# A change to a kernel

A Trainium2 kernel in raw Bass. Each change is traced through the code before it is run; then its result is given, and at the end why.

## The inputs

From the reference program:

~~~python
D_MODEL = 1024
BATCH = 1
SEQ = 1024
DEPTH = 1
DEC_BATCH = 8
DEC_SEQ = 8
PAST_LEN = 8192
PAGE_SIZE = 128
N_META = 16
CHUNK = 64
CONV_W = 4
GDN_HEADS = 4
GDN_DK = 128
GDN_DV = 128
SSD_HEADS = 8
SSD_P = 64
SSD_N = 128
SSD_GROUPS = 2
GDN_QK = GDN_HEADS * GDN_DK
GDN_V = GDN_HEADS * GDN_DV
SSD_INNER = SSD_HEADS * SSD_P
SSD_BC = SSD_GROUPS * SSD_N
MIX_WIDTH = GDN_V + SSD_INNER
GDN_CONV_DIM = 2 * GDN_QK + GDN_V
SSD_CONV_DIM = SSD_INNER + 2 * SSD_BC
IN_DIM = GDN_CONV_DIM + GDN_V + 2 * GDN_HEADS + SSD_INNER + SSD_CONV_DIM + SSD_HEADS
N_EGROUPS = 4
E_PER_GROUP = 8
N_EXPERTS = N_EGROUPS * E_PER_GROUP
TOP_K = 2
D_EXPERT = D_MODEL // 2
MOE_BLOCK = 128
DEEPNORM_ALPHA = (2 * DEPTH) ** 0.25
DEEPNORM_BETA = (8 * DEPTH) ** -0.25
EPS = 1e-6
kernel_name = 'hymba_gdn_ssd_hmoe_step'
~~~

The reference program's inputs, by name, type and shape:

~~~text
x_prompt: float32 [1, 1024, 1024]
x_sample: float32 [8, 8, 1024]
state_gdn: float32 [1, 8, 4, 128, 128]
state_gdn_conv: float32 [1, 8, 3, 1536]
state_ssd: float32 [1, 8, 8, 64, 128]
state_ssd_conv: float32 [1, 8, 3, 1024]
meta_tokens: float32 [16, 1024]
w_in: float32 [1, 1024, 3600]
gdn_conv_w: float32 [1, 4, 1536]
gdn_a_log: float32 [1, 4]
gdn_dt_bias: float32 [1, 4]
gdn_norm_w: float32 [1, 128]
ssd_conv_w: float32 [1, 4, 1024]
ssd_conv_b: float32 [1, 1024]
ssd_a_log: float32 [1, 8]
ssd_dt_bias: float32 [1, 8]
ssd_d: float32 [1, 8]
ssd_norm_w: float32 [1, 512]
w_out: float32 [1, 1024, 1024]
ln1_g: float32 [1, 1024]
ln1_b: float32 [1, 1024]
router_g: float32 [1, 1024, 4]
router_e: float32 [1, 1024, 32]
w1: float32 [1, 32, 1024, 512]
w3: float32 [1, 32, 1024, 512]
w2: float32 [1, 32, 512, 1024]
ln2_g: float32 [1, 1024]
ln2_b: float32 [1, 1024]
~~~

## The kernel

This version passes the check below. Parts that the changes do not touch are left out, as marked.

~~~python
from contextlib import ExitStack
import numpy as np
import concourse.bass as bass
from concourse import mybir
F32 = mybir.dt.float32
I32 = mybir.dt.int32
ALU = mybir.AluOpType
ACT = mybir.ActivationFunctionType
AX = mybir.AxisListType.X
P = 128
D = 1024
KT = D // P
META, SEQ = 16, 1024
SB, SL = 8, 8
TP = META + SEQ
TS = SB * SL
T = TP + TS
C = 104
NT = TP // C
NTT = NT + 1
GH, DK = 4, 128
SH, SP_, SN, SG = 8, 64, 128, 2
NH = GH + SH
CT = 20
CW = 4
E, EG, EPG = 32, 4, 8
DE = 512
BLK = 128
NBMAX = (2 * T) // BLK + E
ALPHA = 2.0 ** 0.25
EPS = 1e-6
NS = 3
TN = T // NS
LEVELS = 7
SLEVELS = 3
# ... lines 36 to 45 stand in the diff
    out = [same & (k <= m), same & (k > m)]
    for level in range(LEVELS):
        b = 2 ** level
        out.append(same & (k // (2 * b) == m // (2 * b)) & (k // b % 2 == 0) & (m // b % 2 == 1))
    return np.stack(out, 1).astype(np.float32)
def constants():
    c = {}
    c["c_masks"] = masks(C, C)
    c["c_smasks"] = masks(TS, SL)
    c["c_ident"] = np.eye(P, dtype=np.float32)
    seq = np.arange(TS) // SL
    c["c_seqrow"] = np.broadcast_to((seq[None, None, :] == np.arange(SB)[None, :, None]), (P, SB, TS)).astype(np.float32)
    c["c_seqcol"] = (seq[:, None] == np.arange(SB)[None, :]).astype(np.float32)
    valid = np.ones((C, NTT), np.float32)
# ... lines 60 to 65 stand in the diff
    c["c_before"] = (k < m).astype(np.float32)
    return c
def program(nc, a):
    ctx = ExitStack()
    with ctx:
        sem_names = {}
        starts = {}
        def sem(*names):
            for n in names:
                sem_names[n] = nc.alloc_semaphore(name=n)
                starts[n] = START.get(n.rstrip("01"), START.get(n, 0))
# ... lines 77 to 85 left out
        S = sem_names
        def sb(name, shape, dt=F32):
            return ctx.enter_context(nc.sbuf_tensor("sb_" + name, shape, dt))
# ... lines 89 to 91 left out
        ones = sb("ones", [P, P])
        mhalf = sb("mhalf", [P, 32])
# ... lines 94 to 100 left out
        lnrow = sb("lnrow", [P, 2, D])
# ... lines 102 to 117 left out
        bank = [ctx.enter_context(nc.psum_tensor(f"bank{i}", [P, 512], F32)) for i in range(8)]
        PE, DVE = nc.tensor, nc.vector
        def bc(ap, *shape):
            return ap.unsqueeze(len(shape) - 1).broadcast_to(list(shape))
        def bc1(ap, *shape):
            return ap.unsqueeze(1).broadcast_to(list(shape))
        A = Arena()
# ... lines 125 to 141 left out
        sem("p_const", "p_x", "p_tap", "p_ones", "h_mm", "h_cp", "h_v", "h_a", "h_gam")
        for r in range(NW):
            sem(*[f"{n}{r}" for n in ("p_w", "p_mm", "p_raw", "p_conv", "p_exp", "p_one", "p_rec", "p_silu", "p_store", "p_state", "p_past")])
# ... lines 145 to 149 left out
        with nc.Block() as block:
            @block.sync
            def _(sp_):
# ... lines 153 to 163 left out
                sp_.dma_start(lnrow[:], a["ln_rows"][:, 0:2, :]).then_inc(S["p_const"], 16)
                def load(j, r):
                    sp_.wait_ge(S[f"p_mm{r}"], j + 1)
                    sp_.dma_start(wring[r], a["w_conv"][bass.ds(NW * j + r, 1)].rearrange("c p k m -> (c p) k m")).then_inc(S[f"p_w{r}"], 16)
                def store(j, r):
                    n = NW * j + r
                    sp_.wait_ge(S[f"p_raw{r}"], j + 2)
                    sp_.dma_start(a["o_pconv"][:, bass.ds(n, 1), :].rearrange("p c s -> p (c s)"), raw[r][:, TP:PADT]).then_inc(S[f"p_state{r}"], 16)
                    sp_.dma_start(a["o_sconv"][:, bass.ds(n, 1), :, :].rearrange("p c b s -> p (c b) s"), sample_part(raw[r], SL, CW - 1)).then_inc(S[f"p_state{r}"], 16)
                    sp_.wait_ge(S[f"p_silu{r}"], j + 1)
                    sp_.dma_start(a["d_conv"][:, :, bass.ds(n, 1), :].rearrange("t p c n -> p (t c) n"),
                                  acc[r][:, 0:TP].rearrange("p (t n) -> p t n", n=C)).then_inc(S[f"p_store{r}"], 16)
                    sp_.dma_start(a["d_sconv"][:, bass.ds(n, 1), :].rearrange("p c n -> p (c n)"), acc[r][:, TP:T]).then_inc(S[f"p_store{r}"], 16)
# ... lines 177 to 189 left out
            def _(act):
                for k in range(KT):
                    act.dma_start(xT[:, k, :], a["xT"][:, k, :]).then_inc(S["p_x"], 16)
                act.wait_ge(S["h_mm"], 1)
                act.activation(sm[:], bank[7][0:C, 0:NTT * 16].rearrange("p (t c) -> p t c", c=16), ACT.Copy).then_inc(S["h_cp"], 1)
                act.wait_ge(S["h_v"], 2)
                act.activation(sp[1], sp[1], ACT.Exp, scale=-1.0).then_inc(S["h_a"], 1)
                act.activation(coef[:, :, BETA:BETA + GH], sm[:, :, 0:GH], ACT.Exp, scale=-1.0).then_inc(S["h_a"], 1)
                act.activation(sp[3], halog.unsqueeze(1).broadcast_to([P, NTT, NH])[0:C], ACT.Exp).then_inc(S["h_a"], 1)
                act.wait_ge(S["h_v"], 3)
                act.activation(sp[2], sp[4], ACT.Ln).then_inc(S["h_a"], 1)
                act.wait_ge(S["h_gam"], 1)
                act.activation(coef[:, 0:NT, EGAM:EGAM + NH], bank[0][0:C, 0:NT * NH].rearrange("p (t c) -> p t c", c=NH), ACT.Exp).then_inc(S["h_a"], 1)
                act.activation(coef[:, 0:NT, EREV:EREV + NH], bank[1][0:C, 0:NT * NH].rearrange("p (t c) -> p t c", c=NH), ACT.Exp).then_inc(S["h_a"], 1)
                act.activation(gend[:], bank[2][:, 0:NT * NH].rearrange("p (t c) -> p t c", c=NH), ACT.Exp).then_inc(S["h_a"], 1)
                act.activation(coef[0:TS, NT, EGAM:EGAM + NH], bank[3][0:TS, 0:NH], ACT.Exp).then_inc(S["h_a"], 1)
                act.activation(coef[0:TS, NT, EREV:EREV + NH], bank[4][0:TS, 0:NH], ACT.Exp).then_inc(S["h_a"], 1)
                act.activation(sgend[:], bank[5][:, 0:SB * NH].rearrange("p (t c) -> p t c", c=NH), ACT.Exp).then_inc(S["h_a"], 1)
                with act.Fori(0, CT // NW) as j:
                    for r in range(NW):
                        act.wait_ge(S[f"p_mm{r}"], j + 2)
                        act.wait_ge(S[f"p_past{r}"], j + 1)
                        b0 = 3 * r
                        done = CW - 1
                        act.activation(raw[r][:, done:done + TN], bank[b0][:, 0:TN], ACT.Copy)
                        act.activation(raw[r][:, done + TN:done + 2 * TN], bank[b0 + 1][:, 0:TN], ACT.Copy)
                        act.activation(raw[r][:, done + 2 * TN:PADT], bank[b0 + 2][:, 0:TP - 2 * TN], ACT.Copy)
                        act.activation(sample_part(raw[r], CW - 1, SL), bank[b0 + 2][:, TP - 2 * TN:TN].rearrange("p (b s) -> p b s", b=SB), ACT.Copy).then_inc(S[f"p_raw{r}"], 1)
                        act.wait_ge(S[f"p_conv{r}"], j + 1)
                        act.activation(eneg[r], acc[r], ACT.Exp, scale=-1.0).then_inc(S[f"p_exp{r}"], 1)
            @block.tensor
            def _(pe):
                pe.wait_ge(S["p_const"], 16 * 12)
                pe.wait_ge(S["p_x"], 16 * KT)
                pe.wait_ge(S["p_ones"], 2)
                for t in range(NTT):
                    n = C if t < NT else TS
                    for k in range(KT):
                        last = pe.matmul(bank[7][0:n, 16 * t:16 * t + 16], xT[:, k, C * t:C * t + n], wsm[:, k, :],
                                         start=(k == 0), stop=(k == KT - 1))
                last.then_inc(S["h_mm"], 1)
                pe.wait_ge(S["h_v"], 6)
                g10 = gdec[:, 0:NT, :].rearrange("p t c -> p (t c)")
                pe.matmul(bank[0][0:C, 0:NT * NH], mask[:, INC, :], g10, start=True, stop=True)
                pe.matmul(bank[1][0:C, 0:NT * NH], mask[:, GT, :], g10, start=True, stop=True)
                pe.matmul(bank[2][:, 0:NT * NH], ones[0:C, :], g10, start=True, stop=True)
                pe.matmul(bank[3][0:TS, 0:NH], smask[:, INC, :], gdec[0:TS, NT, :], start=True, stop=True)
                pe.matmul(bank[4][0:TS, 0:NH], smask[:, GT, :], gdec[0:TS, NT, :], start=True, stop=True)
                pe.matmul(bank[5][:, 0:SB * NH], ones[0:TS, :], sgm.rearrange("p b c -> p (b c)"), start=True, stop=True).then_inc(S["h_gam"], 1)
                pe.wait_ge(S["h_a"], 10)
                with pe.Fori(0, CT // NW) as j:
                    for r in range(NW):
                        pe.wait_ge(S[f"p_w{r}"], 16 * j + 16)
                        pe.wait_ge(S[f"p_raw{r}"], j + 1)
                        for s in range(NS):
                            for k in range(KT):
                                last = pe.matmul(bank[3 * r + s][:, 0:TN], wring[r][:, k, :], xT[:, k, TN * s:TN * s + TN],
                                                 start=(k == 0), stop=(k == KT - 1))
                        last.then_inc(S[f"p_mm{r}"], 1)
# ... lines 249 to 317 left out
        A = Arena()
# ... lines 319 to 348 left out
        at = A(C, GH, C)
        bt = [A(C, GH, C) for _ in range(2)]
        qkm = A(C, GH, C)
        cbd = A(C, SH, C)
        th = A(C, 2, 512)
# ... lines 354 to 368 left out
        rstd = A(C, 4)
        x1 = A(C, D)
        x1T = mixT
        zero = A(P, P)
# ... lines 373 to 380 left out
        sem("z_st", "m_const", "m_zero", "l_cv", "l_xt", "l_xr", "x1_st", "lv_bt", "lv_y", "lv_ysb", "lv_z", "lv_x", "s_misc")
# ... lines 382 to 577 left out
        def tile_vector(e, i, n1, sample):
# ... lines 579 to 605 left out
            e.tensor_scalar(rs[0:n], rs[0:n], EPS, None, ALU.add).then_inc(S["rse"], 1)
            e.wait_ge(S["rp"], n1)
            e.tensor_tensor(kh, k2, bc(rp[0:n, 0:4], n, GH, DK), ALU.mult).then_inc(S["khat"], 1)
            e.wait_ge(S["khat"], n1)
            e.tensor_tensor(kb[0:n], kh, bc(cf[0:n, BETA:BETA + GH], n, GH, DK), ALU.mult).then_inc(S["kb"], 1)
# ... lines 611 to 615 left out
            last.then_inc(S["cbd"], 1)
            e.wait_ge(S["kkqk_ps"], n1 + 1)
            e.tensor_tensor(at[0:n, :, 0:n], bank[4][0:n, 0:GH * n].rearrange("p (h n) -> p h n", n=n), dm[0:n, 0:GH, 0:n], ALU.mult).then_inc(S["at"], 1)
            e.tensor_tensor(qkm[0:n, :, 0:n], bank[5][0:n, 0:GH * n].rearrange("p (h n) -> p h n", n=n), dm[0:n, 0:GH, 0:n], ALU.mult).then_inc(S["qkm"], 1)
            e.wait_ge(S["at"], n1 + 1)
            e.tensor_tensor(bt[0][0:n, :, 0:n], at[0:n, :, 0:n], bc1(mk[0:n, LV, 0:n], n, GH, n), ALU.mult).then_inc(S["a0"], 1)
# ... lines 622 to 649 left out
            e.tensor_tensor(o3, bank[6][0:n, :].rearrange("p (h d) -> p h d", h=GH), bc(cf[0:n, EGAM:EGAM + GH], n, GH, DK), ALU.mult).then_inc(S["o1"], 1)
# ... lines 651 to 660 left out
            e.tensor_tensor(y3, bank[2][0:n, :].rearrange("p (h d) -> p h d", h=SH), bc(cf[0:n, EGAM + GH:EGAM + NH], n, SH, SP_), ALU.mult).then_inc(S["y1"], 1)
# ... lines 662 to 687 left out
            e.tensor_scalar(os_[0:n, 4:6], os_[0:n, 4:6], 1.0 / (4 * 256), EPS, ALU.mult, ALU.add).then_inc(S["osm"], 1)
            e.wait_ge(S["opw"], n1)
            e.scalar_tensor_tensor(op_[0:n, 0:4], op_[0:n, 0:4], 0.5 * DK ** -0.5, rp[0:n, 4:8], ALU.mult, ALU.mult)
            e.tensor_scalar(op_[0:n, 4:6], op_[0:n, 4:6], 0.5, None, ALU.mult).then_inc(S["of"], 1)
            e.wait_ge(S["of"], n1)
            e.tensor_tensor(o3, o3, bc(op_[0:n, 0:4], n, GH, DK), ALU.mult).then_inc(S["on"], 1)
            yg = y[0:n].rearrange("p (g d) -> p g d", g=SG)
            e.tensor_tensor(yg, yg, bc(op_[0:n, 4:6], n, SG, 256), ALU.mult).then_inc(S["s_misc"], 1)
# ... lines 696 to 710 left out
            e.bn_aggr(mv[0:n], st6[0:n].rearrange("p a b -> p (a b)")).then_inc(S["mv"], 1)
            e.wait_ge(S["mv"], n1)
            e.tensor_scalar(rstd[0:n, 0:1], mv[0:n, 1:2], EPS, None, ALU.add).then_inc(S["mve"], 1)
# ... lines 714 to 720 stand in the diff
                e.tensor_scalar(rlog[0:n, NT, :], bank[3][0:n, 0:EG + E], 1.0, None, ALU.mult).then_inc(S["rlog"], 1)
            else:
                e.tensor_scalar(rlog[:, bass.ds(i, 1), :].rearrange("p t c -> p (t c)"), bank[3][0:n, 0:EG + E], 1.0, None, ALU.mult).then_inc(S["rlog"], 1)
        def tile_gpsimd(e, i, n1, sample):
# ... lines 725 to 727 left out
            e.wait_ge(S["d_ps"], i + 1)
            e.tensor_tensor(gm[0:n, :, 0:n], bc1(mk[0:n, INC, 0:n], n, NH, n), bc(cg[0:n], n, NH, n), ALU.mult).then_inc(S["gm"], 1)
            e.wait_ge(S["rse"], n1)
            e.tensor_tensor(rp[0:n], rs[0:n], mhalf[0:n, 0:8], ALU.pow).then_inc(S["rp"], 1)
# ... lines 732 to 735 left out
            e.tensor_tensor(xdt[0:n], x3, bc(cf[0:n, DT:DT + SH], n, SH, SP_), ALU.mult).then_inc(S["xdt"], 1)
            e.tensor_tensor(xdte[0:n], x3, bc(cf[0:n, DTE:DTE + SH], n, SH, SP_), ALU.mult).then_inc(S["xdte"], 1)
            e.wait_ge(S["dexp"], n1)
            e.tensor_tensor(dm[0:n, :, 0:n], dm[0:n, :, 0:n], bc1(mk[0:n, INC, 0:n], n, NH, n), ALU.mult).then_inc(S["dm"], 1)
            e.wait_ge(S["khat"], n1)
            e.tensor_tensor(kgn[0:n], khat[0:n], bc(cf[0:n, NBEG:NBEG + GH], n, GH, DK), ALU.mult).then_inc(S["kgn"], 1)
            e.tensor_tensor(kd[0:n], khat[0:n], bc(cf[0:n, EREV:EREV + GH], n, GH, DK), ALU.mult).then_inc(S["kd"], 1)
            e.wait_ge(S["at"], n1 + 1)
            for l in range(1, nl + 1):
# ... lines 745 to 750 left out
                e.tensor_tensor(bt[l % 2][0:n, :, 0:n], at[0:n, :, 0:n], bc1(mk[0:n, LV + l, 0:n], n, GH, n), ALU.mult).then_inc(S["lv_bt"], 1)
            if not sample:
                e.wait_ge(S["qs_ps"], n1 + 1)
                e.wait_ge(S["u_ps"], n1)
                e.tensor_tensor(St, St, bc(ge[:, 0:GH], P, GH, DK), ALU.mult).then_inc(S["sdec"], 1)
            e.wait_ge(S["xdte"], n1 + 1)
            e.tensor_tensor(x3, x3, bc(srow[0:n], n, SH, SP_), ALU.mult).then_inc(S["y3"], 1)
            e.wait_ge(S["sz"], n1)
            e.tensor_tensor(sz[0:n, 0, :], sz[0:n, 0, :], hrow[0:n, 0, :], ALU.mult).then_inc(S["sza"], 1)
            if not sample:
                e.wait_ge(S["ys_ps"], n1 + 1)
                e.tensor_tensor(Ht.rearrange("p (h d) -> p h d", h=SH), Ht.rearrange("p (h d) -> p h d", h=SH), bc(ge[:, GH:NH], P, SH, SP_), ALU.mult).then_inc(S["hdec"], 1)
# ... lines 763 to 765 left out
            e.tensor_tensor(op_[0:n, 0:6], os_[0:n, 0:6], mhalf[0:n, 0:6], ALU.pow).then_inc(S["opw"], 1)
            e.wait_ge(S["s_misc"], 4 * n1)
            e.tensor_tensor(mixed[0:n, 1, :], y[0:n], hrow[0:n, 1, :], ALU.mult).then_inc(S["mixb"], 1)
# ... lines 769 to 775 stand in the diff
        Ss = A(P, SB, GH, DK)
        um = [t[0:TS, 0:SB * DK].rearrange("p (b d) -> p b d", b=SB) for t in (gm.rearrange("p h n -> p (h n)"), x1)]
        xm = cv.rearrange("p c n -> p (c n)")[0:TS, 0:SB * 256].rearrange("p (b d) -> p b d", b=SB)
        cmk = A(P, SG, SB, TS)
# ... lines 780 to 846 left out
                    last = e.tensor_tensor(d, d, bank[4 if s == 0 else 7][:].rearrange("p (b d) -> p b d", b=2), ALU.add)
                last.then_inc(S["sh_new"], 1)
        def sample_gpsimd(e, n1, n):
# ... lines 850 to 856 stand in the diff
                if h == 0:
                    e.wait_ge(S["qs_ps"], n1 + 1)
                    e.wait_ge(S["u_ps"], n1)
                    for b in range(SB):
                        last = e.tensor_tensor(Ss[:, b], Ss[:, b], bc(sgend[:, b, 0:GH], P, GH, DK), ALU.mult)
                    last.then_inc(S["ss_dec"], 1)
            for g in range(SG):
                if g:
                    e.wait_ge(S["sh_ps"], 2)
                e.tensor_tensor(xm, bc1(xdte[0:n, 4 * g:4 * g + 4, :].rearrange("p h d -> p (h d)"), n, SB, 256), bc(seqcol[:], n, SB, 256), ALU.mult).then_inc(S["sh_xm"], 1)
# ... lines 867 to 873 left out
        with nc.Block() as block:
            @block.sync
            def _(e):
                for k in range(KT):
# ... lines 878 to 880 left out
                e.dma_start(srow, a["ssd_d"]).then_inc(S["m_const"], 16)
                for k in range(KT):
# ... lines 883 to 891 stand in the diff
                    e.dma_start(cv, a["d_conv"][bass.ds(i, 1)].rearrange("t p c n -> (t p) c n")).then_inc(S["l_cv"], 16)
                    e.wait_ge(S["z_ps"], i + 1)
                    e.dma_start(xTs, a["xT"][:, :, bass.ds(i * C, C)]).then_inc(S["l_xt"], 16)
                    e.wait_ge(S["xg"], i + 1)
# ... lines 896 to 901 stand in the diff
                e.dma_start(cv[:, :, 0:TS], a["d_sconv"]).then_inc(S["l_cv"], 16)
                e.wait_ge(S["z_ps"], NT + 1)
                e.dma_start(xTs[:, :, 0:TS], a["xT"][:, :, TP:T]).then_inc(S["l_xt"], 16)
                e.wait_ge(S["xg"], NT + 1)
                e.dma_start(res[0:TS], a["xr"][TP:T, :]).then_inc(S["l_xr"], 16)
# ... lines 907 to 909 left out
                e.dma_start(a["o_pssd"], Ht).then_inc(S["p_out"], 16)
                e.wait_ge(S["z_ps"], NT + 2)
# ... lines 912 to 924 stand in the diff
                e.wait_ge(S["m_zero"], 1)
                with e.Fori(0, NT) as i:
                    n1 = e.snap(i + 1)
                    tile_tensor(e, i, n1, False)
                tile_tensor(e, NT, NT + 1, True)
            @block.scalar
            def _(e):
                with e.Fori(0, NT) as i:
                    n1 = e.snap(i + 1)
                    tile_scalar(e, i, n1, False)
                tile_scalar(e, NT, NT + 1, True)
            @block.vector
            def _(e):
                e.memset(zero, 0.0)
                e.memset(St, 0.0)
                e.memset(Ht, 0.0).then_inc(S["m_zero"], 1)
                e.wait_ge(S["m_const"], 16 * (2 * KT + 3))
                e.wait_ge(S["m_zero"], 1)
                with e.Fori(0, NT) as i:
                    n1 = e.snap(i + 1)
                    tile_vector(e, i, n1, False)
                e.wait_ge(S["gm"], NT + 1)
                e.wait_ge(S["l_cv"], 16 * NTT)
                for g in range(SG):
                    last = e.tensor_tensor(cmk[:, g], bc1(cv[:, 18 + g, 0:TS], P, SB, TS), seqrow[:], ALU.mult)
                last.then_inc(S["ss_cm"], 1)
                tile_vector(e, NT, NT + 1, True)
            @block.gpsimd
            def _(e):
                e.wait_ge(S["m_const"], 16 * (2 * KT + 3))
                with e.Fori(0, NT) as i:
                    n1 = e.snap(i + 1)
                    tile_gpsimd(e, i, n1, False)
                tile_gpsimd(e, NT, NT + 1, True)
# ... lines 959 to 965 stand in the diff
        s3 = [A(C, NTT, EPG) for _ in range(6)]
        g4 = [A(C, NTT, EG) for _ in range(4)]
        col = [A(C, NTT) for _ in range(10)]
        el = A(C, NTT, E)
        oh32 = [A(C, NTT, E) for _ in range(3)]
        tot = [A(P, NTT, E) for _ in range(3)]
        row = [A(P, E) for _ in range(5)]
        cmp_ = A(1, NBMAX, E)
        bexp = A(1, NBMAX)
# ... lines 975 to 977 left out
        rowi = sb("rowi", [P, E], I32)
        pint = sb("pint", [C, 2 * NTT], I32)
# ... lines 980 to 985 stand in the diff
            return t.rearrange("p t (g e) -> p t g e", g=EG)
        begin()
        with nc.Block() as block:
# ... lines 989 to 995 stand in the diff
                e.wait_ge(S["r_sub"], 1)
                e.activation(g4[1], g4[1], ACT.Exp).then_inc(S["r_exp"], 1)
                e.wait_ge(S["r_sub"], 2)
# ... lines 999 to 1012 stand in the diff
                done = [0]
                def step(ins):
                    done[0] += 1
                    ins.then_inc(S["r_v"], 1)
                    e.wait_ge(S["r_v"], done[0])
                def first_max(out, x, n, width, m, work):
                    step(e.tensor_reduce(m, x, AX, ALU.max))
                    step(e.tensor_tensor(work, x, bc(m, C, NTT, width), ALU.is_equal))
                    step(e.tensor_tensor(work, work, bc1(desc[:, 0:width], C, NTT, width), ALU.mult))
# ... lines 1022 to 1028 stand in the diff
                e.tensor_tensor(g4[0], g4[0], bc(valid, C, NTT, EG), ALU.mult).then_inc(S["r_sub"], 1)
                e.wait_ge(S["r_exp"], 1)
                e.wait_ge(S["r_sub"], 1)
                step(e.tensor_reduce(col[2], g4[1], AX, ALU.add))
                step(e.reciprocal(col[2], col[2]))
                step(e.tensor_tensor(t4(el), t4(le), bc(g4[0], C, NTT, EG, EPG), ALU.mult))
# ... lines 1035 to 1051 left out
                src, dst, s_ = 0, 1, 1
                while s_ < NTT:
                    e.tensor_copy(tot[dst][:, 0:s_, :], tot[src][:, 0:s_, :])
                    step(e.tensor_tensor(tot[dst][:, s_:, :], tot[src][:, s_:, :], tot[src][:, 0:NTT - s_, :], ALU.add))
                    src, dst, s_ = dst, src, 2 * s_
# ... lines 1057 to 1070 left out
                pff, bff = pf.rearrange("p j t -> p (j t)"), bf.rearrange("p j t -> p (j t)")
                step(e.tensor_copy(desti[:], flat))
                step(e.tensor_scalar(pint[:], desti[:], BLK - 1, None, ALU.bitwise_and))
                step(e.tensor_copy(pff, pint[:]))
# ... lines 1075 to 1090 stand in the diff
        w3 = A(P, KT, DE)
        w2 = A(P, DE // P, D)
        xg = A(P, D)
        xgT = A(P, KT, P)
        th = A(P, DE)
        hm = A(P, DE)
# ... lines 1097 to 1103 stand in the diff
                return e.value_load(table[0:1, 0:1], min_val=E - 1, max_val=NBMAX - 1)
            @block.sync
            def _(e):
                last = last_block(e)
                def expert(b):
                    return e.value_load(table[0:1, bass.ds(b + 1, 1)], min_val=0, max_val=E - 1)
                def load(dst, src, ex, name):
                    half = dst.shape[1] // 2
                    rows = src.shape[1] // 2
                    for s in range(2):
                        e.dma_start(dst[:, s * half:(s + 1) * half, :],
                                    src[bass.ds(ex, 1), s * rows:(s + 1) * rows, :].rearrange("x (k p) n -> p (x k) n", p=P)).then_inc(S[name], 16)
# ... lines 1116 to 1118 left out
                e.wait_ge(S["e_h1"], 1)
                load(w1, a["w1"], ex1, "w1_in")
                e.wait_ge(S["e_h3"], 2)
                load(w3, a["w3"], ex1, "w3_in")
                load(w2, a["w2"], ex0, "w2_in")
                with e.Fori(1, last) as b:
# ... lines 1125 to 1127 left out
                    e.wait_ge(S["e_h1"], b1)
                    load(w1, a["w1"], ex, "w1_in")
                    e.wait_ge(S["e_h3"], b1 + 1)
                    load(w3, a["w3"], ex, "w3_in")
                    e.wait_ge(S["e_out"], b + 1)
                    load(w2, a["w2"], now, "w2_in")
                ex = expert(last)
                e.wait_ge(S["e_out"], last + 1)
                load(w2, a["w2"], ex, "w2_in")
# ... lines 1137 to 1146 stand in the diff
                def x_transpose(b):
                    e.wait_ge(S["e_x"], 16 * (b + 1))
                    e.wait_ge(S["e_xT"], b + 1)
                    for k in range(KT):
                        mm = e.transpose(bank[2 + k // 4][:, (k % 4) * P:(k % 4 + 1) * P], xg[:, k * P:(k + 1) * P], ident[:])
                    mm.then_inc(S["e_xT_ps"], 1)
# ... lines 1153 to 1157 left out
                def h_transpose(b):
                    e.wait_ge(S["e_hm"], b + 2)
                    e.wait_ge(S["e_hT"], b + 1)
                    for k in range(DE // P):
                        mm = e.transpose(bank[4][:, k * P:(k + 1) * P], hm[:, k * P:(k + 1) * P], ident[:])
                    mm.then_inc(S["e_hT_ps"], 1)
                def down(b):
                    e.wait_ge(S["w2_in"], 32 * (b + 1))
                    e.wait_ge(S["e_hT"], b + 2)
                    e.wait_ge(S["e_eo"], b + 1)
# ... lines 1168 to 1170 left out
                    mm.then_inc(S["e_out"], 1)
                x_transpose(0)
                e.wait_ge(S["e_xT"], 2)
# ... lines 1174 to 1176 left out
                with e.Fori(1, last + 1) as b:
                    b1 = e.snap(b + 1)
                    e.wait_ge(S["e_xT"], b1 + 1)
                    e.wait_ge(S["e_hm"], b + 1)
# ... lines 1181 to 1187 left out
                e.wait_ge(S["e_st"], 16 * (last + 1) + 16)
            @block.scalar
            def _(e):
                last = last_block(e)
                def x_copy(b):
                    e.wait_ge(S["e_xT_ps"], b + 2)
                    e.wait_ge(S["e_h3"], b + 1)
                    for s in range(2):
                        copy = e.activation(xgT[:, 4 * s:4 * s + 4, :].rearrange("p k n -> p (k n)"), bank[2 + s][:], ACT.Copy)
                    copy.then_inc(S["e_xT"], 1)
                def tanh(b):
                    e.wait_ge(S["e_h1"], b + 1)
                    e.wait_ge(S["e_s"], b + 1)
                    e.activation(th, bank[0][:], ACT.Tanh, scale=0.5).then_inc(S["e_th"], 1)
                def h_copy(b):
                    e.wait_ge(S["e_hT_ps"], b + 2)
                    e.wait_ge(S["e_out"], b + 1)
# ... lines 1205 to 1216 stand in the diff
                with e.Fori(1, last + 1) as b:
                    b1 = e.snap(b + 1)
                    bm = e.snap(b - 1)
# ... lines 1220 to 1226 left out
            def _(e):
                last = last_block(e)
                def take(b):
                    e.wait_ge(S["e_x"], 16 * b)
                    e.wait_ge(S["e_xT_ps"], b + 1)
                    e.tensor_scalar(idx[:], slot[:, bass.ds(b, 1)], 1.0, None, ALU.mult).then_inc(S["e_idx"], 1)
                def gate(b):
                    e.wait_ge(S["e_th"], b + 1)
                    e.wait_ge(S["e_hT_ps"], b + 1)
                    e.scalar_tensor_tensor(hm, th, 1.0, bank[0][:], ALU.add, ALU.mult).then_inc(S["e_s"], 1)
# ... lines 1237 to 1366 stand in the diff
    w = f["w_in"][0]
    qkv, z_a, b_a, a_a, z_b, xbc, dt_b = np.split(w, np.cumsum([1536, 512, GH, GH, 512, 1024]), axis=1)
    def kp(m):
        return m.reshape(-1, P, m.shape[1]).transpose(1, 0, 2)
    def rows(*v):
        return np.broadcast_to(np.stack(v, 0)[None], (P, len(v), v[0].shape[0]))
# ... lines 1373 to 1397 left out
def kernel(**inputs):
# ... lines 1399 to 1402 left out
    aps = {n: nc.dram_tensor(n, v.shape, mybir.dt.from_np(v.dtype), kind="ExternalInput").ap() for n, v in arrays.items()}
    aps.update({n: nc.dram_tensor(n, s, F32, kind="ExternalOutput").ap() for n, s in OUTPUTS.items()})
    aps.update({n: nc.dram_tensor(n, s, F32, kind="Internal").ap() for n, s in SCRATCH.items()})
# ... lines 1406 to 1416 left out
~~~

## The check

Each version is built for the chip and then run in the instruction-level simulator with its race detector on. The run must end, and the outputs must be finite and agree with the reference within bounds. A version can fail by a data race, a semaphore race, a deadlock, NaN or inf, wrong values, a read of memory that it has not written, or a refusal by the build. The simulator fills memory that was never written with NaN and refuses most reads of bytes that still belong to an earlier tile.

## Change 1, to the kernel above

~~~diff
--- before.py
+++ after.py
@@ -36,10 +36,10 @@
 BETA, EGAM, EREV, NBEG, DT, DTE = 0, 4, 16, 28, 32, 40
 NCF = 48
 START = dict.fromkeys((
-    "at", "c_g", "c_sum", "cbd", "d_ps", "e_eo", "e_h3", "e_hT", "e_hT_ps", "e_hm", "e_out", "e_s", "e_xT",
+    "at", "cbd", "d_ps", "e_eo", "e_h3", "e_hT", "e_hT_ps", "e_hm", "e_out", "e_s", "e_xT",
     "e_xT_ps", "gm", "h_ps", "hdec", "hnew", "kd", "kgn", "kkqk_ps", "mixb", "mt_ps", "o2", "p_mm", "p_raw",
     "qkm", "qs_ps", "rlog", "snew", "x1t_ps", "xdte", "xg", "y1", "y4", "ys_ps", "z_ps"), 1)
-START.update({"c_out": 16, "e_st": 16, "p_state": 32, "p_store": 32, "x1_st": 16})
+START.update({"p_state": 32, "p_store": 32, "x1_st": 32})
 def masks(n, block):
     k, m = np.arange(n)[:, None], np.arange(n)[None, :]
     same = k // block == m // block
@@ -60,6 +60,7 @@
     valid[TS:, NT] = 0
     c["c_valid"] = valid
     c["c_tok"] = ((np.arange(C)[:, None] + C * np.arange(NTT)[None, :]) * valid).astype(np.float32)
+    c["c_spare"] = (T + np.arange(P, dtype=np.float32)[:, None] * np.ones((1, 1), np.float32))
     c["c_iota"] = np.broadcast_to(np.arange(P, dtype=np.float32), (P, P)).copy()
     c["c_desc"] = np.broadcast_to(EPG - np.arange(EPG, dtype=np.float32), (C, EPG)).copy()
     k, m = np.arange(C)[:, None], np.arange(C)[None, :]
@@ -714,7 +715,7 @@
             e.wait_ge(S["rstd"], n1)
             e.scalar_tensor_tensor(rstd[0:n, 2:3], mv[0:n, 0:1], -1.0, rstd[0:n, 1:2], ALU.mult, ALU.mult).then_inc(S["nmr"], 1)
             e.wait_ge(S["xg"], n1 + 1)
-            e.wait_ge(S["x1_st"], 16 * i + 16)
+            e.wait_ge(S["x1_st"], 32 * i + 32)
             e.tensor_tensor(x1[0:n], x1[0:n], lnrow[0:n, 1, :], ALU.add).then_inc(S["x1"], 1)
             e.wait_ge(S["lg_ps"], n1)
             if sample:
@@ -769,7 +770,7 @@
             e.wait_ge(S["mve"], n1)
             e.tensor_tensor(rstd[0:n, 1:2], rstd[0:n, 0:1], mhalf[0:n, 0:1], ALU.pow).then_inc(S["rstd"], 1)
             e.wait_ge(S["xn"], n1)
-            e.wait_ge(S["x1_st"], 16 * i + 16)
+            e.wait_ge(S["x1_st"], 32 * i + 32)
             e.wait_ge(S["x1t_ps"], i + 1)
             e.tensor_tensor(x1[0:n], res[0:n], lnrow[0:n, 0, :], ALU.mult).then_inc(S["xg"], 1)
         sem("ss_in", "sh_in", "ss_wm", "ss_qm", "ss_cm", "ss_um", "ss_ps", "ss_dec", "ss_new", "sh_xm", "sh_ps", "sh_dec", "sh_new", "p_out")
@@ -850,7 +851,7 @@
             for h in range(GH):
                 e.wait_ge(S["u"], n1)
                 if h == 1:
-                    e.wait_ge(S["x1_st"], 16 * NT + 16)
+                    e.wait_ge(S["x1_st"], 32 * NT + 32)
                 if h >= 2:
                     e.wait_ge(S["ss_ps"], h - 1)
                 e.tensor_tensor(um[h % 2], bc1(u[0:n, h, :], n, SB, DK), bc(seqcol[:], n, SB, DK), ALU.mult).then_inc(S["ss_um"], 1)
@@ -883,9 +884,9 @@
                     e.dma_start(wo[:, k, :], a["w_out"][:, k, :]).then_inc(S["m_const"], 16)
                 e.dma_start(Ss[:], a["state_gdn"]).then_inc(S["ss_in"], 16)
                 e.wait_ge(S["m_zero"], 1)
+                e.dma_start(a["d_x1"][T:T + P, :].rearrange("p (s c) -> p s c", c=P),
+                            zero.unsqueeze(1).broadcast_to([P, KT, P])).then_inc(S["z_st"], 16)
                 with e.Fori(0, NT) as i:
-                    e.dma_start(a["d_eo"][bass.ds((E + 2 * i) * BLK, 2 * BLK), :].rearrange("(p r) (s c) -> p (r s) c", r=2, c=P),
-                                zero.unsqueeze(1).broadcast_to([P, 2 * KT, P])).then_inc(S["z_st"], 16)
                     e.wait_ge(S["qs_ps"], i + 1)
                     e.wait_ge(S["ys_ps"], i + 1)
                     e.wait_ge(S["kkqk_ps"], i + 1)
@@ -896,6 +897,7 @@
                     e.dma_start(res, a["xr"][bass.ds(i * C, C), :]).then_inc(S["l_xr"], 16)
                     e.wait_ge(S["x1"], i + 1)
                     e.dma_start(a["d_x1"][bass.ds(i * C, C), :], x1).then_inc(S["x1_st"], 16)
+                    e.dma_start(a["d_acc"][bass.ds(i * C, C), :], x1).then_inc(S["x1_st"], 16)
                 e.wait_ge(S["qs_ps"], NT + 1)
                 e.wait_ge(S["ys_ps"], NT + 1)
                 e.wait_ge(S["kkqk_ps"], NT + 1)
@@ -912,13 +914,14 @@
                 e.dma_start(Hs, a["state_ssd"]).then_inc(S["sh_in"], 16)
                 e.wait_ge(S["x1"], NT + 1)
                 e.dma_start(a["d_x1"][TP:T, :], x1[0:TS]).then_inc(S["x1_st"], 16)
+                e.dma_start(a["d_acc"][TP:T, :], x1[0:TS]).then_inc(S["x1_st"], 16)
                 e.wait_ge(S["ss_new"], 4)
                 e.wait_ge(S["sh_new"], 4)
                 e.dma_start(a["o_sgdn"], Ss[:]).then_inc(S["p_out"], 16)
                 e.dma_start(a["o_sssd"], Hs).then_inc(S["p_out"], 16)
-                e.wait_ge(S["x1_st"], 16 * NTT + 16)
+                e.wait_ge(S["x1_st"], 32 * NTT + 32)
                 e.wait_ge(S["p_out"], 64)
-                e.wait_ge(S["z_st"], 16 * NT)
+                e.wait_ge(S["z_st"], 16)
             @block.tensor
             def _(e):
                 e.wait_ge(S["m_const"], 16 * (2 * KT + 3))
@@ -959,7 +962,9 @@
         next_stage()
         A = Arena()
         ohp = A(C, 2 * NTT, P)
-        ohb = A(C, 2 * NTT, NBMAX)
+        ohb = A(C, 2 * NTT, 3, NBMAX)
+        spare = A(P, 1)
+        unused = A(P, NBMAX)
         iota, tok, valid = A(P, P), A(C, NTT), A(C, NTT)
         before = A(C, C)
         desc = A(C, EPG)
@@ -980,6 +985,7 @@
         desti = sb("desti", [C, 2 * NTT], I32)
         gates = sb("gates", [C, 2, NTT])
         slot = sb("slot", [P, NBMAX + 1])
+        sgate = sb("sgate", [P, NBMAX + 1])
         table = sb("table", [1, 2 + NBMAX], I32)
         sem("r_in", "r_v", "r_sub", "r_exp", "r_pe", "r_done")
         def t4(t):
@@ -989,7 +995,7 @@
             @block.sync
             def _(e):
                 e.dma_start(lnrow[:], a["ln_rows"][:, 2:4, :]).then_inc(S["r_in"], 16)
-                for dst, name in ((iota, "c_iota"), (tok, "c_tok"), (valid, "c_valid"), (before, "c_before"), (desc, "c_desc")):
+                for dst, name in ((iota, "c_iota"), (tok, "c_tok"), (valid, "c_valid"), (before, "c_before"), (desc, "c_desc"), (spare, "c_spare")):
                     e.dma_start(dst, a[name]).then_inc(S["r_in"], 16)
             @block.scalar
             def _(e):
@@ -999,14 +1005,14 @@
                 e.activation(col[3], col[3], ACT.Exp).then_inc(S["r_exp"], 1)
             @block.tensor
             def _(e):
-                e.wait_ge(S["r_in"], 16 * 6)
+                e.wait_ge(S["r_in"], 16 * 7)
                 e.wait_ge(S["r_sub"], 3)
                 ohs = oh32[2].rearrange("p t e -> p (t e)")
                 e.matmul(bank[0][0:C, 0:NTT * E], before, ohs, start=True, stop=True)
                 e.matmul(bank[1][:, 0:NTT * E], ones[0:C, :], ohs, start=True, stop=True).then_inc(S["r_pe"], 1)
                 e.wait_ge(S["r_sub"], 4)
                 for m in range(2 * NTT):
-                    last = e.matmul(bank[2][:, 0:NBMAX], ohp[:, m, :], ohb[:, m, :], start=(m == 0), stop=(m == 2 * NTT - 1))
+                    last = e.matmul(bank[2][:, 0:3 * NBMAX], ohp[:, m, :], ohb[:, m, :, :].rearrange("p a b -> p (a b)"), start=(m == 0), stop=(m == 2 * NTT - 1))
                 last.then_inc(S["r_pe"], 1)
             @block.vector
             def _(e):
@@ -1022,7 +1028,8 @@
                     step(e.tensor_reduce(n, work, AX, ALU.max))
                     step(e.tensor_tensor(out, work, bc(n, C, NTT, width), ALU.is_equal))
                 e.memset(slot[:], 0.0)
-                e.wait_ge(S["r_in"], 16 * 6)
+                e.memset(sgate[:], 0.0)
+                e.wait_ge(S["r_in"], 16 * 7)
                 lg, le = rlog[:, :, 0:EG], rlog[:, :, EG:EG + E]
                 first_max(g4[0], lg, col[1], EG, col[0], g4[2])
                 step(e.tensor_tensor(g4[1], lg, bc(col[0], C, NTT, EG), ALU.subtract))
@@ -1075,16 +1082,22 @@
                 step(e.tensor_scalar(pint[:], desti[:], 7, None, ALU.logical_shift_right))
                 step(e.tensor_copy(bff, pint[:]))
                 step(e.tensor_tensor(ohp, bc1(iota[0:C], C, 2 * NTT, P), bc(pff, C, 2 * NTT, P), ALU.is_equal))
-                step(e.tensor_tensor(ohb, bc1(iota[0:C, 0:NBMAX], C, 2 * NTT, NBMAX), bc(bff, C, 2 * NTT, NBMAX), ALU.is_equal))
+                plain = ohb[:, :, 2, :]
+                step(e.tensor_tensor(plain, bc1(iota[0:C, 0:NBMAX], C, 2 * NTT, NBMAX), bc(bff, C, 2 * NTT, NBMAX), ALU.is_equal))
                 for j in range(2):
-                    last = e.tensor_tensor(ohb[:, j * NTT:(j + 1) * NTT], ohb[:, j * NTT:(j + 1) * NTT], bc(tok, C, NTT, NBMAX), ALU.mult)
+                    half = slice(j * NTT, (j + 1) * NTT)
+                    step(e.tensor_tensor(plain[:, half], plain[:, half], bc(valid, C, NTT, NBMAX), ALU.mult))
+                    e.tensor_tensor(ohb[:, half, 0, :], plain[:, half], bc(tok, C, NTT, NBMAX), ALU.mult)
+                    last = e.tensor_tensor(ohb[:, half, 1, :], plain[:, half], bc(gates[:, j, :], C, NTT, NBMAX), ALU.mult)
                 last.then_inc(S["r_sub"], 1)
                 step(e.tensor_tensor(cmp_, bc1(end[0:1], 1, NBMAX, E), bc(iota[0:1, 0:NBMAX], 1, NBMAX, E), ALU.is_le))
                 step(e.tensor_reduce(bexp, cmp_, AX, ALU.add))
                 step(e.tensor_scalar(table[0:1, 1:1 + NBMAX], bexp, float(E - 1), None, ALU.min))
                 step(e.tensor_scalar(table[0:1, 0:1], end[0:1, E - 1:E], 1.0, None, ALU.subtract))
                 e.wait_ge(S["r_pe"], 2)
-                step(e.tensor_copy(slot[:, 0:NBMAX], bank[2][:, 0:NBMAX]))
+                step(e.tensor_scalar(unused, bank[2][:, 2 * NBMAX:3 * NBMAX], -1.0, 1.0, ALU.mult, ALU.add))
+                step(e.scalar_tensor_tensor(slot[:, 0:NBMAX], unused, spare[:, 0:1], bank[2][:, 0:NBMAX], ALU.mult, ALU.add))
+                step(e.tensor_scalar(sgate[:, 0:NBMAX], bank[2][:, NBMAX:2 * NBMAX], 1.0 / ALPHA, None, ALU.mult))
         next_stage()
         A = Arena()
         w1 = A(P, KT, DE)
@@ -1097,7 +1110,9 @@
         hT = A(P, DE // P, P)
         eo = A(P, D)
         idx = sb("idx", [P, 1], I32)
-        sem("w1_in", "w3_in", "w2_in", "e_idx", "e_x", "e_xT_ps", "e_xT", "e_h1", "e_h3", "e_th", "e_s", "e_hm", "e_hT_ps", "e_hT", "e_out", "e_eo", "e_st", "e_go")
+        oidx = sb("oidx", [P, 1], I32)
+        ogate = A(P, 1)
+        sem("w1_in", "w3_in", "w2_in", "e_idx", "e_x", "e_xT_ps", "e_xT", "e_h1", "e_h3", "e_th", "e_s", "e_hm", "e_hT_ps", "e_hT", "e_out", "e_eo", "e_og", "e_st", "e_go")
         begin()
         with nc.Block() as block:
             def last_block(e):
@@ -1137,10 +1152,21 @@
             @block.gpsimd
             def _(e):
                 last = last_block(e)
-                with e.Fori(1, last + 3) as n:
-                    e.wait_ge(S["e_go"], 1)
+                def gather(n):
                     e.wait_ge(S["e_idx"], n)
                     e.indirect_dma_start(xg, None, a["d_x1"], bass.IndirectOffsetOnAxis(ap=idx[:, 0:1], axis=0)).then_inc(S["e_x"], 16)
+                def scatter(b):
+                    e.wait_ge(S["e_eo"], b + 2)
+                    e.wait_ge(S["e_st"], 16 * b + 16)
+                    e.indirect_dma_start(a["d_acc"], bass.IndirectOffsetOnAxis(ap=oidx[:, 0:1], axis=0), eo, None, compute_op=ALU.add).then_inc(S["e_st"], 16)
+                e.wait_ge(S["e_go"], 1)
+                e.dma_start(a["d_acc"][T:T + P, :], eo).then_inc(S["e_st"], 16)
+                gather(1)
+                gather(2)
+                with e.Fori(1, last + 1) as b:
+                    gather(b + 2)
+                    scatter(b - 1)
+                scatter(last)
             @block.tensor
             def _(e):
                 last = last_block(e)
@@ -1205,12 +1231,11 @@
                     e.activation(hT.rearrange("p k n -> p (k n)"), bank[4][:], ACT.Copy).then_inc(S["e_hT"], 1)
                 def out_copy(b):
                     e.wait_ge(S["e_out"], b + 2)
+                    e.wait_ge(S["e_og"], b + 1)
                     e.wait_ge(S["e_st"], 16 * b + 16)
                     for s in range(2):
-                        copy = e.activation(eo[:, s * 512:(s + 1) * 512], bank[5 + s][:], ACT.Copy)
+                        copy = e.activation(eo[:, s * 512:(s + 1) * 512], bank[5 + s][:], ACT.Copy, scale=ogate[:, 0:1])
                     copy.then_inc(S["e_eo"], 1)
-                    e.wait_ge(S["e_eo"], b + 2)
-                    e.dma_start(a["d_eo"][bass.ds(b * BLK, BLK), :], eo).then_inc(S["e_st"], 16)
                 x_copy(0)
                 tanh(0)
                 x_copy(1)
@@ -1237,130 +1262,106 @@
                     e.wait_ge(S["e_s"], b + 2)
                     e.wait_ge(S["e_h3"], b + 2)
                     e.tensor_tensor(hm, hm, bank[1][:], ALU.mult).then_inc(S["e_hm"], 1)
-                e.memset(th[0:1, 0:1], 0.0).then_inc(S["e_go"], 1)
+                def mark(b):
+                    e.wait_ge(S["e_st"], 16 * b + 16)
+                    e.tensor_scalar(oidx[:], slot[:, bass.ds(b, 1)], 1.0, None, ALU.mult)
+                    e.tensor_scalar(ogate, sgate[:, bass.ds(b, 1)], 1.0, None, ALU.mult).then_inc(S["e_og"], 1)
+                e.memset(eo, 0.0).then_inc(S["e_go"], 1)
                 take(0)
                 take(1)
                 gate(0)
                 with e.Fori(1, last + 1) as b:
                     take(b + 1)
+                    mark(b - 1)
                     gate(b)
+                mark(last)
         next_stage()
         A = Arena()
-        r0 = [A(C, D) for _ in range(2)]
-        r1 = [A(C, D) for _ in range(2)]
-        xa = [A(C, D) for _ in range(2)]
-        yo = [A(C, D) for _ in range(2)]
-        gcol = [A(C, 2) for _ in range(2)]
-        st = [A(C, 2, 6) for _ in range(2)]
-        mv2 = [A(C, 2) for _ in range(2)]
-        rv = [A(C, 4) for _ in range(2)]
-        cidx = [sb(f"cidx{r}", [C, 2], I32) for r in range(2)]
-        names = ("c_idx", "c_r", "c_x", "c_xa", "c_t", "c_sum", "c_st", "c_mv", "c_mve", "c_rstd", "c_nmr", "c_xn", "c_g", "c_y", "c_out")
-        for r in range(2):
-            sem(*[f"{n}{r}" for n in names])
-        sem("c_go")
+        NR = 6
+        acc_ = [A(C, D) for _ in range(NR)]
+        yo = [A(C, D) for _ in range(3)]
+        st = [A(C, 2, 6) for _ in range(NTT)]
+        mv2 = [A(C, 2) for _ in range(NTT)]
+        rv = [A(C, 4) for _ in range(NTT)]
+        NY = 3
+        sem("c_go", "c_st", "c_mv", "c_mve", "c_rstd", "c_nmr", "c_xn", "c_g", "c_y")
+        sem(*[f"c_x{r}" for r in range(NR)], *[f"c_out{r}" for r in range(NY)])
+        def rows_of(t):
+            return C if t < NT else TS
         begin()
         with nc.Block() as block:
-            def step_vector(e, r, j, j1, t, n):
-                e.wait_ge(S[f"c_sum{r}"], j + 1)
-                if n == C:
-                    for q in range(2):
-                        e.tensor_scalar(gcol[r][:, q:q + 1], gates[:, q, bass.ds(t, 1)], 1.0, None, ALU.mult)
-                        last = e.tensor_scalar(cidx[r][:, q:q + 1], desti[:, bass.ds(t + q * NTT, 1)], 1.0, None, ALU.mult)
-                else:
-                    for q in range(2):
-                        e.tensor_scalar(gcol[r][0:n, q:q + 1], gates[0:n, q, t:t + 1], 1.0, None, ALU.mult)
-                        last = e.tensor_scalar(cidx[r][0:n, q:q + 1], desti[0:n, t + q * NTT:t + q * NTT + 1], 1.0, None, ALU.mult)
-                last.then_inc(S[f"c_idx{r}"], 1)
-            def sums(e, r, j, j1, n):
-                e.wait_ge(S[f"c_r{r}"], 32 * j1)
-                e.wait_ge(S[f"c_xa{r}"], j1)
-                e.wait_ge(S[f"c_idx{r}"], j1)
-                e.scalar_tensor_tensor(xa[r][0:n], r0[r][0:n], gcol[r][0:n, 0:1], xa[r][0:n], ALU.mult, ALU.add).then_inc(S[f"c_t{r}"], 1)
-                e.wait_ge(S[f"c_t{r}"], j1)
-                e.scalar_tensor_tensor(xa[r][0:n], r1[r][0:n], gcol[r][0:n, 1:2], xa[r][0:n], ALU.mult, ALU.add).then_inc(S[f"c_sum{r}"], 1)
-                e.wait_ge(S[f"c_sum{r}"], j1 + 1)
-                for s in range(2):
-                    last = e.bn_stats(st[r][0:n, s, :], xa[r][0:n, s * 512:(s + 1) * 512])
-                last.then_inc(S[f"c_st{r}"], 1)
+            @block.sync
+            def _(e):
+                for t in range(NTT):
+                    n = rows_of(t)
+                    if t >= NR:
+                        e.wait_ge(S["c_g"], t - NR + 1)
+                    e.dma_start(acc_[t % NR][0:n], a["d_acc"][t * C:t * C + n, :]).then_inc(S[f"c_x{t % NR}"], 16)
+            @block.vector
+            def _(e):
+                e.memset(rv[0][0:1, 3:4], 0.0).then_inc(S["c_go"], 1)
+                def stats(t):
+                    n = rows_of(t)
+                    e.wait_ge(S[f"c_x{t % NR}"], 16 * (t // NR) + 16)
+                    for s in range(2):
+                        last = e.bn_stats(st[t][0:n, s, :], acc_[t % NR][0:n, s * 512:(s + 1) * 512])
+                    last.then_inc(S["c_st"], 1)
+                    e.wait_ge(S["c_go"], 1)
+                    e.wait_ge(S["c_st"], t + 1)
+                    e.bn_aggr(mv2[t][0:n], st[t][0:n].rearrange("p a b -> p (a b)")).then_inc(S["c_mv"], 1)
+                    e.wait_ge(S["c_mv"], t + 1)
+                    e.tensor_scalar(rv[t][0:n, 0:1], mv2[t][0:n, 1:2], EPS / ALPHA ** 2, None, ALU.add).then_inc(S["c_mve"], 1)
+                def shift(t):
+                    n = rows_of(t)
+                    e.wait_ge(S["c_rstd"], t + 1)
+                    e.scalar_tensor_tensor(rv[t][0:n, 2:3], mv2[t][0:n, 0:1], -1.0, rv[t][0:n, 1:2], ALU.mult, ALU.mult).then_inc(S["c_nmr"], 1)
+                def finish(t):
+                    n = rows_of(t)
+                    e.wait_ge(S["c_g"], t + 1)
+                    e.tensor_tensor(yo[t % NY][0:n], yo[t % NY][0:n], lnrow[0:n, 1, :], ALU.add).then_inc(S["c_y"], 1)
+                for t in range(NTT + 2):
+                    if t < NTT:
+                        stats(t)
+                        shift(t)
+                    if t >= 2:
+                        finish(t - 2)
+            @block.gpsimd
+            def _(e):
                 e.wait_ge(S["c_go"], 1)
-                e.wait_ge(S[f"c_st{r}"], j1)
-                e.bn_aggr(mv2[r][0:n], st[r][0:n].rearrange("p a b -> p (a b)")).then_inc(S[f"c_mv{r}"], 1)
-                e.wait_ge(S[f"c_mv{r}"], j1)
-                e.tensor_scalar(rv[r][0:n, 0:1], mv2[r][0:n, 1:2], EPS, None, ALU.add).then_inc(S[f"c_mve{r}"], 1)
-                e.wait_ge(S[f"c_rstd{r}"], j1)
-                e.scalar_tensor_tensor(rv[r][0:n, 2:3], mv2[r][0:n, 0:1], -1.0, rv[r][0:n, 1:2], ALU.mult, ALU.mult).then_inc(S[f"c_nmr{r}"], 1)
-                e.wait_ge(S[f"c_g{r}"], j1 + 1)
-                e.tensor_tensor(yo[r][0:n], yo[r][0:n], lnrow[0:n, 1, :], ALU.add).then_inc(S[f"c_y{r}"], 1)
-            def gathers(e, r, j1, n):
-                e.wait_ge(S["c_go"], 1)
-                e.wait_ge(S[f"c_idx{r}"], j1)
-                e.indirect_dma_start(r0[r][0:n], None, a["d_eo"], bass.IndirectOffsetOnAxis(ap=cidx[r][0:n, 0:1], axis=0)).then_inc(S[f"c_r{r}"], 16)
-                e.indirect_dma_start(r1[r][0:n], None, a["d_eo"], bass.IndirectOffsetOnAxis(ap=cidx[r][0:n, 1:2], axis=0)).then_inc(S[f"c_r{r}"], 16)
-            def scale(e, r, j, j1, n):
-                e.wait_ge(S[f"c_mve{r}"], j1)
-                e.tensor_tensor(rv[r][0:n, 1:2], rv[r][0:n, 0:1], mhalf[0:n, 0:1], ALU.pow).then_inc(S[f"c_rstd{r}"], 1)
-                e.wait_ge(S[f"c_xn{r}"], j1)
-                e.wait_ge(S[f"c_out{r}"], 16 * j + 16)
-                e.tensor_tensor(yo[r][0:n], xa[r][0:n], lnrow[0:n, 0, :], ALU.mult).then_inc(S[f"c_g{r}"], 1)
-            def acts(e, r, j, j1, n, half):
-                if half == 0:
-                    e.wait_ge(S[f"c_x{r}"], 16 * j1)
-                    e.activation(xa[r][0:n], xa[r][0:n], ACT.Copy, scale=ALPHA).then_inc(S[f"c_xa{r}"], 1)
-                else:
-                    e.wait_ge(S[f"c_nmr{r}"], j1)
-                    e.activation(xa[r][0:n], xa[r][0:n], ACT.Identity, bias=rv[r][0:n, 2:3], scale=rv[r][0:n, 1:2]).then_inc(S[f"c_xn{r}"], 1)
-            ROUNDS = NT // 2
-            @block.sync
-            def _(e):
-                with e.Fori(0, ROUNDS) as j:
-                    j1 = e.snap(j + 1)
-                    for r in range(2):
-                        e.wait_ge(S[f"c_g{r}"], j + 1)
-                        e.dma_start(xa[r], a["d_x1"][bass.ds((2 * j + r) * C, C), :]).then_inc(S[f"c_x{r}"], 16)
-                    for r in range(2):
-                        e.wait_ge(S[f"c_y{r}"], j1)
-                        e.dma_start(a["o_y"][bass.ds((2 * j + r) * C, C), :], yo[r]).then_inc(S[f"c_out{r}"], 16)
-                e.wait_ge(S["c_g0"], ROUNDS + 1)
-                e.dma_start(xa[0][0:TS], a["d_x1"][TP:T, :]).then_inc(S["c_x0"], 16)
-                e.wait_ge(S["c_y0"], ROUNDS + 1)
-                e.dma_start(a["o_y"][TP:T, :], yo[0][0:TS]).then_inc(S["c_out0"], 16)
-                e.wait_ge(S["c_out0"], 16 * (ROUNDS + 1) + 16)
-                e.wait_ge(S["c_out1"], 16 * ROUNDS + 16)
-            @block.gpsimd
-            def _(e):
-                with e.Fori(1, ROUNDS + 1) as j1:
-                    for r in range(2):
-                        gathers(e, r, j1, C)
-                    j = e.snap(j1 - 1)
-                    for r in range(2):
-                        scale(e, r, j, j1, C)
-                gathers(e, 0, ROUNDS + 1, TS)
-                scale(e, 0, ROUNDS, ROUNDS + 1, TS)
+                def rstd(t):
+                    n = rows_of(t)
+                    e.wait_ge(S["c_mve"], t + 1)
+                    e.tensor_tensor(rv[t][0:n, 1:2], rv[t][0:n, 0:1], mhalf[0:n, 0:1], ALU.pow).then_inc(S["c_rstd"], 1)
+                def gain(t):
+                    n = rows_of(t)
+                    e.wait_ge(S["c_xn"], t + 1)
+                    if t >= NY:
+                        e.wait_ge(S[f"c_out{t % NY}"], 16 * (t // NY))
+                    e.tensor_tensor(yo[t % NY][0:n], acc_[t % NR][0:n], lnrow[0:n, 0, :], ALU.mult).then_inc(S["c_g"], 1)
+                for t in range(NTT + 1):
+                    if t < NTT:
+                        rstd(t)
+                    if t >= 1:
+                        gain(t - 1)
             @block.scalar
             def _(e):
-                with e.Fori(0, ROUNDS) as j:
-                    j1 = e.snap(j + 1)
-                    for half in range(2):
-                        for r in range(2):
-                            acts(e, r, j, j1, C, half)
-                for half in range(2):
-                    acts(e, 0, ROUNDS, ROUNDS + 1, TS, half)
-            @block.vector
-            def _(e):
-                e.memset(rv[0][0:1, 3:4], 0.0).then_inc(S["c_go"], 1)
-                with e.Fori(0, ROUNDS) as j:
-                    j1 = e.snap(j + 1)
-                    for r in range(2):
-                        step_vector(e, r, j, j1, 2 * j + r, C)
-                    for r in range(2):
-                        sums(e, r, j, j1, C)
-                step_vector(e, 0, ROUNDS, ROUNDS + 1, NT, TS)
-                sums(e, 0, ROUNDS, ROUNDS + 1, TS)
+                def put(t):
+                    n = rows_of(t)
+                    e.wait_ge(S["c_y"], t + 1)
+                    e.dma_start(a["o_y"][t * C:t * C + n, :], yo[t % NY][0:n]).then_inc(S[f"c_out{t % NY}"], 16)
+                for t in range(NTT + 3):
+                    if t < NTT:
+                        n = rows_of(t)
+                        e.wait_ge(S["c_nmr"], t + 1)
+                        e.activation(acc_[t % NR][0:n], acc_[t % NR][0:n], ACT.Identity, bias=rv[t][0:n, 2:3], scale=rv[t][0:n, 1:2]).then_inc(S["c_xn"], 1)
+                    if t >= 3:
+                        put(t - 3)
+                for r in range(NY):
+                    e.wait_ge(S[f"c_out{r}"], 16 * len(range(r, NTT, NY)))
 OUTPUTS = {
     "o_y": (T, D), "o_pgdn": (P, GH, DK), "o_pssd": (P, SH * SP_), "o_pconv": (P, CT, CW - 1),
     "o_sgdn": (P, SB, GH, DK), "o_sssd": (P, SB, SH * SP_), "o_sconv": (P, CT, SB, CW - 1)}
-SCRATCH = {"d_conv": (NT, P, CT, C), "d_sconv": (P, CT, TS), "d_x1": (T, D), "d_eo": ((E + 2 * NT) * BLK, D)}
+SCRATCH = {"d_conv": (NT, P, CT, C), "d_sconv": (P, CT, TS), "d_x1": (T + P, D), "d_acc": (T + P, D)}
 def layouts(i):
     f = {k: np.asarray(v) for k, v in i.items()}
     x = np.concatenate([f["meta_tokens"], f["x_prompt"][0], f["x_sample"].reshape(TS, D)], 0)
~~~

### Trace

1. The hunks in order.
   - START: drops c_g, c_sum, c_out and e_st; x1_st now starts at 32.
   - `constants`: adds c_spare, shape (P,1).
   - Mixer waits: x1_st counts go from 16 to 32 per tile (vector, gpsimd, sample).
   - Mixer sync: one zero DMA into `d_x1[T:T+P]` replaces those into d_eo; x1 also goes to d_acc; the z_st wait becomes 16.
   - Router: ohb gains a dim of 3; spare, unused and sgate are added; r_in counts 7 DMAs; bank 2 takes 147 columns.
   - Experts: oidx, ogate and e_og are added; gpsimd scatters eo into d_acc with add; ACT scales by ogate; vector gets `mark`.
   - Combine: rewritten with 6 acc_ slots, 3 yo slots and single semaphores, but for c_x and c_out, which stay one per slot.
   - SCRATCH: d_x1 and d_acc have T+P rows; d_eo is gone.

2. x1_st. The start is 32 and each tile adds two DMAs of 16. Tile 0 waits 32, which is met at once. Tile 5 waits 192 = 32 + 5·32, so all ten earlier DMAs have landed. The sample tile waits 352 = 32 + 10·32. The end waits `32 * NTT + 32` = 384 = 32 + 11·32. Two DMAs share one semaphore, and the Trainium skill's DMA page warns about early fills from the later one. Every wait here asks for the full total issued so far, so no partial count can satisfy it.

3. Spare rows of d_x1. `zero` [P,P] broadcast to [P,8,128] matches the rearranged destination [128,8,128]. The DMA follows `e.wait_ge(S["m_zero"], 1)`. z_st starts at 0 and gets 16; the block's end waits 16. The rows are written before any gather in a later block.

4. Router operands. NBMAX = 2208//128 + 32 = 49, so 3·49 = 147 columns, under the 512 fp32 of one bank. ohb is 22·147·4 = 12936 bytes, up from 4312; the router arena is far smaller than the mixer's, and its total cannot be formed. r_in: lnrow plus six constants makes 7, and both waits say `16 * 7`.

5. Is every third of ohb written before the matmul reads it? `plain` (index 2) is written for all 22 m, then multiplied by valid per half, each under `step`. Index 0 and index 1 are written per half from `plain`. Only the last instruction bears r_sub's fourth increment. The other three precede it on the same Vector queue, which the Trainium skill calls strict FIFO, and an earlier pair (`op_`, then "of") relies on the same order. PE waits r_sub 4, whose count of increments is unchanged.

6. Could gates hold NaN in rows 64..103 of tile 10, which the old combine read only as `0:n`? NaN times a zero in `plain` would poison bank 2. Gates come from the same logits as oh32, and oh32 is contracted over all C rows by `before` and `ones` in the passing code. With finite logits, masked `g4[0]` gives el = 0 and the exponentials stay finite. The exact gates lines are left out; what is printed gives no sign of NaN.

7. slot and sgate. `unused` = 1 − used, written under `step`. The scalar_tensor_tensor has one PSUM input, one SBUF input and a [P,1] SBUF scalar, which is legal by the PSUM page's limit of one. A used slot holds its token; an unused slot p holds 1104+p, at most 1231, inside T+P = 1232. Column 49 of slot is zero by memset, an in-bounds row.

8. Do indices repeat within one scatter? A block belongs to one expert, a token picks two distinct experts, and spare rows are distinct per partition, so all 128 are unique. Two scatters to the same token come from different blocks and are ordered by e_st.

9. e_st by hand. It starts at 0. `e.memset(eo, 0.0)` raises e_go, gpsimd waits 1, and the DMA to `d_acc[T:T+P]` makes it 16. mark(0) and out_copy(0) wait 16. scatter(0) waits e_eo 2 (start 1, one out_copy) and e_st 16, giving 32. Block 5 waits 96 = 16 + 5·16, so scatter(4) is done before eo, oidx or ogate change. PE ends on `16 * (last + 1) + 16`, which is the spare DMA plus last+1 scatters: exact.

10. Does scatter see its oidx? mark writes oidx, then ogate with e_og; out_copy waits e_og b+1, then raises e_eo, which scatter awaits. The oidx write has no increment of its own but precedes the ogate write in the FIFO, so the chain closes. An activation takes a per-partition pointer scale, so `ogate[:, 0:1]` is legal.

11. Deadlock in the experts? gpsimd runs gather(1), gather(2), then gather(b+2), scatter(b−1). For b=1, gather(3) needs take(2), at the head of the vector's trip 1, which needs gather 2 and x_transpose(1). mark(0) follows and needs only the spare DMA. scatter(0) needs out_copy(0), which needs mark(0). In trip b, mark(b−1) needs scatter(b−2), issued in gpsimd trip b−1 behind gather(b+1), whose take(b) ran in vector trip b−1. Last: gather(last+2) needs take(last+1); mark(last) needs scatter(last−1); scatter(last) follows. Some PE and ACT loop lines are left out; the printed dependencies all point backwards.

12. Combine loads. Slot t%6 is reloaded after c_g ≥ t−5, so gain(t−6), its last reader, is done. c_x0 gives 16, then 32, matching `16 * (t // NR) + 16`. One DMA per semaphore is in flight.

13. Combine order. gain(3) waits c_out0 16, from put(0) in ACT trip 3, which needs c_nmr 4 (vector trip 3) and c_y 1 (finish(0), vector trip 2). stats/shift(5) needs rstd(5), behind gain(3). In general gain(t) needs finish(t−3) from vector trip t−1, while gpsimd stands in trip t+1: no cycle. The final waits are 64, 64 and 48 for 4, 4 and 3 stores.

14. Values. The sum is x1 + Σ(g/α)·out, the old sum over α. Variance shrinks by α², and eps is `EPS / ALPHA ** 2`, so the normalised rows are equal. d_acc starts as x1, written in the mixer and waited by 384. Every c_ semaphore that lost its start of 1 is now counted from 0 (`c_g` t+1).

15. No step left a fault. The riskiest new access is the accumulate scatter into d_acc from eo and oidx; `e.wait_ge(S["e_st"], 16 * b + 16)` in mark, out_copy and scatter closes it. Residual doubt is in the left-out gates lines and the space total. The forecast is a pass.

Verdict before the run: it passes the check (chance of passing: 82 in 100).

### Result

The version passed the check.

## Why change 1 passed

A near version failed with a data race:

~~~text
RaceCondition: Single-core race (core 0)
WRITE(sb_arena) without proper synchronization with prior op WRITE(sb_arena) that updates c_x0 to 16, but this WRITE only waited on c_x0 >= 0 since its last clear or decrement (203 increments before that are not counted). Both are SDMA packets (numbered per (queue, engine) ring, over the whole run, in the order their producers registered them): prior is packets on HWDGE queue of SP (qSPDynamicHW) engines 0,1,2,3,4,5,6,7,8,9,10,11,12 (#392 on engine 0); current is packets on HWDGE queue of SP (qSPDynamicHW) engines 0,1,2,3,4,5,6,7,8,9,10,11,12 (#398 on engine 0): same ring (engine 0), but no pa [cut]
[cut]
~~~

From that version to this one:

~~~diff
--- before.py
+++ after.py
@@ -37,5 +37,5 @@
 NCF = 48
 START = dict.fromkeys((
-    "at", "c_g", "c_sum", "cbd", "d_ps", "e_eo", "e_h3", "e_hT", "e_hT_ps", "e_hm", "e_out", "e_s", "e_xT",
+    "at", "cbd", "d_ps", "e_eo", "e_h3", "e_hT", "e_hT_ps", "e_hm", "e_out", "e_s", "e_xT",
     "e_xT_ps", "gm", "h_ps", "hdec", "hnew", "kd", "kgn", "kkqk_ps", "mixb", "mt_ps", "o2", "p_mm", "p_raw",
     "qkm", "qs_ps", "rlog", "snew", "x1t_ps", "xdte", "xg", "y1", "y4", "ys_ps", "z_ps"), 1)
~~~

The place most easily broken is the reload of an `acc_` slot in the new combine. The sync engine issues eleven loads into six slots, and only `e.wait_ge(S["c_g"], t - NR + 1)` holds back loads 6 to 10. The wait is meant to say that `gain(t - 6)`, the slot's last reader, has finished. It says so only if `c_g` starts at 0: then load 6 waits for 1, which `gain(0)` gives after `c_xn`, and so after load 0 has landed.

The near version differs only in `START`, where `"c_g"` and `"c_sum"` still start at 1. No `c_sum` semaphore is left, so `c_g` is the live difference. Load 6 then passes its wait at once. The message shows two writes of `sb_arena` on the SP queue, the first of which raises `c_x0` to 16, the second having waited on `c_x0 >= 0` only, #392 and #398 on engine 0. Six apart, they are likely loads 0 and 6 into `acc_[0]`; the message does not name the tiles.

In the kernel before the change a start of 1 was right: the load waited `c_g{r}` for `j + 1`, a lap ahead. The rule comes from the code: a start value must match its wait's count. The DMA page adds that same-queue transfers are not ordered. The near version on a chip: not run.

The trace in hindsight. The forecast was right. Step 12 decided it: load t waits for `c_g` of t − 5, so `gain(t−6)` is done, and step 14 adds that `c_g` is "now counted from 0", the condition the near version lacks. Step 15 named the scatter as the riskiest access, yet the near run failed at the `acc_` reload. Step 6 rested on left-out gates lines and step 11 partly on left-out PE and ACT loops; step 4 left the space total open. The pass settles all three for the simulator: finite outputs, no deadlock, and a build that fits.

To carry over. When a rewrite keeps a semaphore's name but changes its wait from "one lap ahead" to a plain count, check its start value in the table: an old start of 1 lets the first slot reload pass before the reader, or even the earlier load, is done.
